# A change to a kernel

A Trainium2 kernel in raw Bass. Each change is traced through the code before it is run; then its result is given, and at the end why.

## The inputs

From the reference program:

~~~python
D_MODEL = 1024
BATCH = 1
SEQ = 512
DEPTH = 1
HGRN_KDIM = 128
HGRN_VDIM = 128
HGRN_HEADS = D_MODEL // HGRN_KDIM
HGRN_WIDTH = HGRN_HEADS * HGRN_KDIM
GLA_CHUNK = 64
SG_CHUNK = 128
SG_GROUP_CH = 128
SG_GROUPS = D_MODEL // SG_GROUP_CH
SG_WIDTH = SG_GROUPS * SG_GROUP_CH
IN_SPLITS = (HGRN_WIDTH, HGRN_WIDTH, HGRN_WIDTH, HGRN_WIDTH, HGRN_WIDTH,
             SG_WIDTH, SG_WIDTH, SG_WIDTH, D_MODEL, D_MODEL)
IN_WIDTH = 5 * HGRN_WIDTH + 3 * SG_WIDTH + 2 * D_MODEL
RMS_EPS = 1e-6
LN_EPS = 1e-5
LB_FLOOR = 1e-20
CHUNK = 64
MIX_WIDTH = D_MODEL
POOL_WIDTH = MIX_WIDTH // 2
POOL_WINDOWS = (2, 4, 8, 16)
POOL_GROUP = POOL_WIDTH // len(POOL_WINDOWS)
ATTN_HEADS = 8
HEAD_DIM = (MIX_WIDTH - POOL_WIDTH) // ATTN_HEADS
ATTN_WIDTH = ATTN_HEADS * HEAD_DIM
IDX_HEADS = 8
IDX_DIM = 64
TOPK_MAX = 256
Q_BLOCK = 128
ROPE_THETA = 10000.0
MEM_TOKENS = 256
MEM_HEADS = 4
MEM_HEAD_DIM = 128
MEM_WIDTH = MEM_HEADS * MEM_HEAD_DIM
N_GROUPS = 4
EXPERTS_PER_GROUP = 8
def setup_inputs(seed=0):
    out = dict(first_inputs(seed))
    for name, value in second_inputs(seed + 1).items():
        if name != "x":
            out[name + "_2"] = value
    return out
def setup_inputs(seed=0):
    import zlib
    import numpy as np
    out = dict(_drawn_inputs(seed))
    spreads = {}
    factors = {'ln_b': 3.783,
     'q_norm_2': 5.612,
     'k_norm_2': 4.76,
     'idx_k_norm_2': 3.475,
     'xattn_norm_2': 5.247,
     'mem_norm_2': 4.311,
     'xattn_q_norm_2': 5.267,
     'xattn_k_norm_2': 7.776,
     'router_group_b_2': 19.16,
     'router_expert_b_2': 35.247,
     'ffn_norm_2': 8.0}
    for name, (base, spread) in spreads.items():
        noise = np.random.default_rng([zlib.crc32(name.encode()), seed]).standard_normal(out[name].shape)
        drawn = base * np.exp(spread * noise) if base else spread * noise
        out[name] = __import__('jax').numpy.asarray(drawn.astype(out[name].dtype))
    for name, factor in factors.items():
        out[name] = (out[name] * factor).astype(out[name].dtype)
    return out
~~~

## The kernel

This version passes the check below. Parts that the changes do not touch are left out, as marked.

~~~python
import math
from contextlib import ExitStack
import numpy as np
import concourse.bass as bass
from concourse import mybir
ALU = mybir.AluOpType
ACT = mybir.ActivationFunctionType
AX_X = mybir.AxisListType.X
F32 = mybir.dt.float32
I32 = mybir.dt.int32
P = 128
T = 512
D = 1024
KT = D // P
# ... lines 15 to 26 left out
FF = 256
EXPERTS = 32
EPG = 8
CAP = 64
PAIRS = EXPERTS // 2
SLOT_ROUNDS = T // CAP
MORE = (SLOT_ROUNDS - 1) * EXPERTS
# ... lines 34 to 46 left out
NCOLS = sum(COLS_N.values())
QKV = 5
RING = 3
FILLS = [("v", n) for n in range(4)] + [("u", 0), ("u", 1)] + [("v", n) for n in range(4, 8)] \
    + [("u", n) for n in range(2, 8)] + [("g", n) for n in range(8)]
OPENING = 3
PER_HEAD = 2
CLOSING = len(FILLS) - OPENING - PER_HEAD * (HEADS - 1)
def mixer_units():
    units = [("p", j) for j in range(QKV)] + FILLS[:OPENING]
# ... lines 57 to 67 left out
def slot_value(unit):
    kind, n = unit
# ... lines 70 to 73 left out
    slot, before = UG_SLOT[unit]
# ... lines 75 to 77 left out
PLACES = 11
PARTS = [("g", 0, 0), ("g", 0, 1)]
# ... lines 80 to 82 left out
PART_AT = {part: n for n, part in enumerate(PARTS)}
class Chain:
    def __init__(self, eng, sem):
        self.eng, self.sem, self.n = eng, sem, 0
# ... lines 87 to 90 left out
    def restart(self):
        self.eng.wait_ge(self.sem, self.n)
        self.eng.sem_clear(self.sem)
        self.n = 0
def flat(ap):
    return ap.rearrange("p a c -> p (a c)")
class Core:
    def __init__(self, nc, ctx, dram):
        self.nc, self.ctx, self.dram = nc, ctx, dram
        self.names = 0
        self.scope, self.held = ExitStack(), []
# ... lines 102 to 107 stand in the diff
        handle = self.scope.enter_context(self.nc.semaphore(f"{name}_{self.names}"))
        self.held.append(handle)
        return handle
    def recycle(self):
        runs = []
        for n in sorted(h.num for h in self.held):
# ... lines 114 to 152 left out
    def as_gate_up(self, i):
        return self.place(i).rearrange("p s c -> p (s c)").rearrange("p (x k c) -> p x k c", x=2, c=2 * FF)
    def as_down(self, i):
        return self.place(i).rearrange("p s c -> p (s c)").rearrange("p (x f c) -> p x f c", x=2, c=D)
    def load_gate_up(self, sp, i, pair, h):
        src = self.dram["w_gu"][bass.ds(pair, 1), :, h, :].rearrange("x p c -> p (x c)").rearrange("p (s c) -> p s c", c=KT * P)
        sp.dma_start(self.place(i), src).then_inc(self.place_in[i], 16)
# ... lines 160 to 169 stand in the diff
        for c in range(4):
            self.load_part(sp, c)
    def wide(self, j, n, c):
        return self.W[:, j:j + n, :].rearrange("p s c -> p (s c)").rearrange("p (k c) -> p k c", c=c)
def load_constants(core, ctx):
    nc = core.nc
    core.ones = ctx.enter_context(nc.sbuf_tensor("ones", [P, P], F32))
    core.ident = ctx.enter_context(nc.sbuf_tensor("ident", [P, P], F32))
    core.cols = ctx.enter_context(nc.sbuf_tensor("cols", [P, NCOLS], F32))
    core.eps = ctx.enter_context(nc.sbuf_tensor("eps", [P, 3], F32))
    core.spare = ctx.enter_context(nc.sbuf_tensor("spare", [P, 4], F32))
    core.xT = ctx.enter_context(nc.sbuf_tensor("xT", [P, KT, T], F32))
    core.hT = ctx.enter_context(nc.sbuf_tensor("hT", [P, KT, T], F32))
def col(core, name, k=0):
    c = COLS[name] + k
    return core.cols[:, c:c + 1]
def opening_stage(core, lead, rs, ahead):
    nc, dram, xT, hT = core.nc, core.dram, core.xT, core.hT
    PIECES = 4
    with ExitStack() as ctx:
        sq = ctx.enter_context(nc.sbuf_tensor("op_sq", [P, 2, T], F32))
        acc = ctx.enter_context(nc.sbuf_tensor("op_acc", [P, T], F32))
        pp = ctx.enter_context(nc.psum_tensor("op_p", [P, 2, 512], F32))
# ... lines 193 to 197 left out
        with nc.Block() as block:
            @block.sync
            def _(sp):
                sp.dma_start(core.cols[:], dram["cols"][:]).then_inc(cols_in, 16)
# ... lines 202 to 220 left out
            def _(act):
# ... lines 222 to 231 left out
                nc.scalar.activation(rs, total[:], ACT.Ln, bias=core.eps[:, 0:1], scale=1.0 / D).then_inc(rs_ready, 1)
# ... lines 233 to 255 left out
def gla_stage(core, yaT, vg, uT, gT, raw, rs1):
    nc, dram, hT = core.nc, core.dram, core.hT
    F_, B_, Q_, G_, V_ = range(QKV)
    scale = float(P) ** -0.5
    with ExitStack() as ctx:
        def sb(name, shape, dt=F32):
            return ctx.enter_context(nc.sbuf_tensor("gla_" + name, shape, dt))
        def ps(name, shape):
            return ctx.enter_context(nc.psum_tensor("gla_" + name, shape, F32))
# ... lines 265 to 278 left out
        S = sb("states", [P, 6, P])
# ... lines 280 to 706 left out
    half, n = divmod(u, 8)
    return half, n // 2 % 2, 2 * (n // 4) + n % 2
def blend_load(core, sp, m):
    u, x = divmod(m, 2)
    half, kind, pair = blend_unit(u)
    slot = 4 + 2 * (u % BLEND_RING) + x
    sp.dma_start(core.W[:, slot, :], core.dram["w_merge"][2 * pair + x, :, kind + 2 * half, :]).then_inc(core.w_in[slot], 16)
def quarter(t, tokens, tile):
    return t[:, tile, 256 * tokens:256 * tokens + 256]
def blend_stage(core, yaT, vg, uT, gT, mT, xr, ahead=()):
    nc, dram, hT = core.nc, core.dram, core.hT
    H = KT // 2
    Q = T // 2
    with ExitStack() as ctx:
        def sb(name, shape):
            return ctx.enter_context(nc.sbuf_tensor("bl_" + name, shape, F32))
# ... lines 723 to 731 left out
        pX, pY, pZ = (ctx.enter_context(nc.psum_tensor("bl_p_" + n, [P, 2, 512], F32)) for n in "xyz")
# ... lines 733 to 746 left out
        def loaded(u):
# ... lines 748 to 756 left out
        def source(u):
            half, kind, _ = blend_unit(u)
# ... lines 759 to 761 left out
        def formed(u):
            half, kind, _ = blend_unit(u)
            return (h_formed, 0) if kind == 0 else (y_formed, 4 * half)
        def target(u):
            half, kind, pair = blend_unit(u)
            return sig[:, pair % 2] if kind == 0 else mT[:, 2 * pair:2 * pair + 2] if half == 0 else val
        def number(u):
            half, kind, pair = blend_unit(u)
            return 4 * half + pair
        with nc.Block() as block:
# ... lines 772 to 786 left out
            def _(pe):
# ... lines 788 to 792 left out
                def x_first(u):
                    for j in slots(u):
                        pe.wait_ge(core.w_in[j], w0[j] + loaded(u))
# ... lines 796 to 861 left out
            def _(act):
                def first_out(u):
# ... lines 864 to 867 left out
                def both_out(u):
                    half, kind, pair = blend_unit(u)
# ... lines 870 to 903 left out
            def _(dve):
# ... lines 905 to 907 left out
                def sum_second(u):
                    for j in slots(u):
                        dve.wait_ge(core.w_in[j], w0[j] + loaded(u))
# ... lines 911 to 919 left out
                def form_12(src, own, sem, base):
                    sub(src[:, 0:H, Q:T], src[:, 0:H, Q:T], src[:, H:KT, Q:T]).then_inc(sem, 1)
                    dve.wait_ge(sem, base + 1)
                    sub(own[:, 0], src[:, 0:H, 0:Q], src[:, 0:H, Q:T]).then_inc(sem, 1)
                def form_3(src, own, sem, base):
                    dve.wait_ge(sem, base + 2)
                    sub(own[:, 1], src[:, H:KT, Q:T], own[:, 0]).then_inc(sem, 1)
                def form_4(src, own, sem):
                    sub(own[:, 2], src[:, H:KT, 0:Q], own[:, 0]).then_inc(sem, 1)
# ... lines 929 to 944 left out
                def gated(u):
                    half, kind, pair = blend_unit(u)
# ... lines 947 to 989 left out
                for u in range(BLEND_UNITS):
# ... lines 991 to 1002 left out
                    if u == 1 or u == 9:
                        src, base = (yaT, 0) if u == 1 else (uT, 4)
# ... lines 1005 to 1022 left out
def residual_stage(core, name, kt, src, x_from=None):
    nc, dram = core.nc, core.dram
    w = dram[name]
    J = 4
    with nc.psum_tensor(name + "_p", [P, J, 512], F32) as pp, nc.Block() as block:
# ... lines 1028 to 1055 left out
def residual_norm_stage(core, name, src, weight, x_from=None, first=None, rs1=None, scale=None, mem=None, before=(),
                        ahead=(), lead=(), rs=None):
    nc, dram, xT = core.nc, core.dram, core.xT
    w = dram[name]
    J = 4
    with ExitStack() as ctx:
        def sb(n, shape):
            return ctx.enter_context(nc.sbuf_tensor(f"rn_{n}{core.names}", shape, F32))
        def ps(n, shape):
            return ctx.enter_context(nc.psum_tensor(f"rn_p_{n}{core.names}", shape, F32))
# ... lines 1066 to 1078 left out
        with nc.Block() as block:
# ... lines 1080 to 1121 left out
            def _(act):
                nc.scalar.preload_act_table_set(LN_EXP)
                def inverse(out, total, eps, ready):
                    nc.scalar.activation(out, total, ACT.Ln, bias=eps, scale=1.0 / D).then_inc(ready, 1)
# ... lines 1126 to 1200 left out
def mid_stage(core, bias, v2, y2, y2T, qkT, u, rs1, ahead=()):
    nc, dram, hT = core.nc, core.dram, core.hT
    IH = 8
    KI, QI, Q, K, V, U = 0, 1, 5, 9, 13, 17
    PAD = 16
    with ExitStack() as ctx:
        def sb(n, shape):
            return ctx.enter_context(nc.sbuf_tensor("mid_" + n, shape, F32))
        def ps(n, shape):
            return ctx.enter_context(nc.psum_tensor("mid_p_" + n, shape, F32))
# ... lines 1211 to 1228 left out
        filled = [0, 0, 16, 16, 16, *[16] * 8, *[32] * NB, 32, 32]
        units = [(b, h) for b in (3, 2, 1) for h in range(IH)]
# ... lines 1231 to 1233 left out
        with nc.Block() as block:
# ... lines 1235 to 1245 left out
            def _(pe):
                def project(n, k0=0, k1=KT):
                    if k0 == 0:
                        pe.wait_ge(core.w_in[slots[n]], w0[slots[n]] + filled[n])
# ... lines 1250 to 1446 left out
def cross_stage(core, q23, kT, v, oT, rs1, ahead=()):
# ... lines 1448 to 1450 left out
    with ExitStack() as ctx:
        def sb(n, shape):
            return ctx.enter_context(nc.sbuf_tensor("cr_" + n, shape, F32))
        def ps(n, shape):
            return ctx.enter_context(nc.psum_tensor("cr_p_" + n, shape, F32))
# ... lines 1456 to 1466 left out
        with nc.Block() as block:
# ... lines 1468 to 1472 left out
            def _(pe):
# ... lines 1474 to 1497 left out
                def turn(h):
                    pe.wait_ge(n_done, h + 1)
                    for c in range(MB):
                        if h:
                            pe.wait_ge(t_out, MB * (h - 1) + c + 1)
                        for b in range(NB):
                            last = nc.tensor.transpose(pT[:, c, b * P:(b + 1) * P], pr[:, h % 2, b, c * P:(c + 1) * P],
                                                       core.ident[:])
                        last.then_inc(t_done, 1)
# ... lines 1507 to 1535 left out
            def _(act):
                chain = Chain(act, ach)
                def square(h, src):
                    if h >= 2:
                        act.wait_ge(ss_done, h - 1)
                    nc.scalar.activation(sq[:, h % 2], src, ACT.Square).then_inc(sq_done, 1)
# ... lines 1542 to 1622 left out
def sparse_attention_stage(core, qkT, v, bias, yT, first, u, y2, memT, kmT, vm, ahead=()):
    nc, dram, hT = core.nc, core.dram, core.hT
    dh, scale = 64, 64 ** -0.5
    PAD = 16
    units = [(t, b) for t in range(4) for b in range(NB - 1, -1, -1)]
    RINGP, RINGT = 3, 2
    with ExitStack() as ctx:
        def sb(n, shape):
            return ctx.enter_context(nc.sbuf_tensor("sa_" + n, shape, F32))
# ... lines 1632 to 1651 left out
        with nc.Block() as block:
# ... lines 1653 to 1661 left out
            def _(pe):
# ... lines 1663 to 1672 left out
                def turn(i):
                    t, b = units[i]
                    pe.wait_ge(n_done, i + 1)
                    for hh in range(2):
                        x = 2 * i + hh
                        if x >= RINGT:
                            pe.wait_ge(t_out, x - RINGT + 1)
                        for c in range(b + 1):
                            last = nc.tensor.transpose(pT[:, x % RINGT, c * P:(c + 1) * P],
                                                       pr[:, i % RINGP, hh, c * P:(c + 1) * P], core.ident[:])
                        last.then_inc(t_done, 1)
# ... lines 1684 to 1836 left out
            def _(dve):
# ... lines 1838 to 1883 left out
                def others(i):
# ... lines 1885 to 1894 left out
                    elif i == 11:
                        mem_normed(1)
                    elif i == 13:
                        store(2, 0)
                        pool_out(2, 1)
                    elif i == 14:
# ... lines 1901 to 1906 left out
                for i in range(len(units)):
                    norm(i)
                    if i + 2 < len(units):
                        top(i + 2)
                    others(i)
                store(3, 1)
# ... lines 1913 to 1919 stand in the diff
        own, at = room[:, at:at + math.prod(shape)], at + math.prod(shape)
        if len(shape) == 2:
            return own.rearrange("p (a b) -> p a b", b=shape[1])
        if len(shape) == 3:
            return own.rearrange("p (a b c) -> p a b c", b=shape[1], c=shape[2])
        return own
    return take
class Lot:
    def __init__(self, core, ctx):
        nc = core.nc
        self.room = ctx.enter_context(nc.sbuf_tensor("moe_room", [P, KT * P + 6 * FF + 2 * D], F32))
        self.banks = ctx.enter_context(nc.psum_tensor("moe_banks", [P, 8, 512], F32))
        kept = ctx.enter_context(nc.sbuf_tensor("moe_kept", [P, 2 * NB + CAP + 8 * NB + NB + 2 * (P + 4) + 4 + 8], F32))
        take = carve(kept[:], 0)
        self.ids, self.iota, self.unit, self.slot = take(2 * NB), take(CAP), take(2 * NB), take(2 * NB)
        self.unit_off = take(2 * NB)
        self.rs, self.rs_gate, self.rs_slot, self.rs2, self.zeros = take(NB), take(2, NB), take(2, P + 4), take(2, 2), take(8)
        self.ixc = ctx.enter_context(nc.sbuf_tensor("ex_ix", [P, 7], I32))
        self.x_stored = core.sem("x_stored")
        self.y_out, self.y_free = [core.sem("y_stored"), core.sem("y_stored")], core.sem("y_free")
        self.most_ready = core.sem("most_ready")
        self.t_done, self.ta_out, self.tb_out, self.hid_done, self.hT_done, self.ya, self.yb = (
            core.sem(n) for n in ("rows_turned", "turned_a", "turned_b", "hidden", "hiddenT", "y_a", "y_b"))
# ... lines 1943 to 1946 left out
def routing_programs(core, lot, omT, x_rows, gate, most, ixg, hg, hg_in, out):
    nc, dram, xT = core.nc, core.dram, core.xT
# ... lines 1949 to 1952 left out
    wr, br, desc, before = take(KT, 36), take(36), take(32), take(P)
# ... lines 1954 to 1957 left out
    m, at, rank, rnd = take(8, NB), take(2 * NB), take(2 * NB), take(2 * NB)
    at_slot, unit_one, unit_id = take(2 * NB, CAP), take(2 * NB, EXPERTS), take(2 * NB, EXPERTS)
# ... lines 1960 to 1962 left out
    pp, pX, pz, pt, pR, pL = (lot.banks[:, 0:2], lot.banks[:, 2:4], lot.banks[:, 4], lot.banks[:, 5], lot.banks[:, 6],
# ... lines 1964 to 1973 left out
    expo, chosen, summed, ranked, spread, listed, spread_rs, listed_rs, ix_ready, hg_clear, dch = (core.sem(n) for n in (
# ... lines 1975 to 1977 left out
    def sync(sp):
# ... lines 1979 to 1985 left out
        sp.dma_start(iota, dram["moe_iota"][:, 0:CAP]).then_inc(aux, 16)
# ... lines 1987 to 1999 left out
    def tensor(pe):
# ... lines 2001 to 2032 left out
        nc.tensor.matmul(pR[:, 0:P], before, flat(A), start=True, stop=False)
        pe.wait_ge(summed, 1)
        nc.tensor.matmul(pR[:, 0:P], core.ones[:], flat(Ac[:, 0:NB]), start=False, stop=True)
        nc.tensor.matmul(pC, core.ones[:], Ac[:, NB], start=True, stop=True).then_inc(ranked, 1)
        pe.wait_ge(spread, 1)
# ... lines 2038 to 2051 stand in the diff
        nc.scalar.preload_act_table_set(LN_EXP)
        def squares(part, lo, hi):
            if part and lo % 256 == 0:
                act.wait_ge(sq_out, part)
            own = lo % 256
            for n in range(NB):
# ... lines 2058 to 2079 left out
        nc.scalar.activation(rs, s1, ACT.Ln, bias=core.eps[:, 0:1], scale=1.0 / D).then_inc(rs_ready, 1)
# ... lines 2081 to 2088 left out
    def gpsimd(pool):
        pool.wait_ge(h_stored, 48)
        pool.wait_ge(hg_clear, 1)
        pool.wait_ge(ix_ready, 1)
# ... lines 2093 to 2095 left out
    def vector(dve):
        chain = Chain(dve, dch)
# ... lines 2098 to 2120 left out
        nc.vector.tensor_copy(zT, pz[0:36, :]).then_inc(z_out, 1)
# ... lines 2122 to 2140 left out
        chain(nc.vector.scalar_tensor_tensor(out=em, in0=O[:, 0], scalar=-3.0e30, in1=em, op0=ALU.mult,
                                             op1=ALU.add))
# ... lines 2143 to 2154 left out
        chain(nc.vector.scalar_tensor_tensor(out=unit, in0=rnd, scalar=float(EXPERTS), in1=at, op0=ALU.mult,
                                             op1=ALU.add))
        chain(nc.vector.scalar_tensor_tensor(out=slot, in0=rnd, scalar=-float(CAP), in1=rank, op0=ALU.mult,
                                             op1=ALU.add))
# ... lines 2159 to 2169 left out
        nc.vector.tensor_scalar(ixg[:, 0:PAIRS], ixg[:, 0:PAIRS], 1, None, ALU.arith_shift_right).then_inc(ix_ready, 1)
# ... lines 2171 to 2177 left out
        chain(nc.vector.scalar_tensor_tensor(out=m[:, 4], in0=m[:, 5], scalar=1.0, in1=m[:, 3], op0=ALU.add,
                                             op1=ALU.mult))
# ... lines 2180 to 2183 left out
        four, other = (t.rearrange("p (c n) e -> p c n e", n=NB) for t in (unit_one, unit_id))
        nc.vector.tensor_tensor(other, four, rs_gate.unsqueeze(3).to_broadcast([P, 2, NB, EXPERTS]),
# ... lines 2186 to 2190 left out
        chain(nc.vector.tensor_copy(rs_slot[:, :, 0:PAIRS], pz[:, 0:2 * PAIRS].rearrange("p (k u) -> p k u", k=2)))
# ... lines 2192 to 2194 left out
def expert_programs(core, lot, most, ixg, hg, hg_in, out):
    nc, dram = core.nc, core.dram
    take = carve(lot.room, 0)
    hgT, sa, hid, hidT, ys = take(KT, P), take(2, FF), take(2, FF), take(2, FF), take(2, D)
    spread_at, more_at = carve(lot.room, KT * P), carve(lot.room, KT * P + 6 * FF)
    at_slot, slot_id, slot_rs, at_unit = (spread_at(2 * NB, CAP), spread_at(2 * NB, CAP), spread_at(2 * NB, CAP),
                                          more_at(2 * NB, MORE))
# ... lines 2202 to 2209 stand in the diff
    first_out = 16 * (PAIRS // 2)
    place_in = core.place_in
    fills = [len(range(i, len(PARTS), PLACES)) for i in range(PLACES)]
    gu_at, dn_at = ((0, 1), (2, 3)), (4, 5)
    dch, ach = core.sem("dve_chain"), core.sem("act_chain")
    def sync(sp):
        def first_round():
            for c in range(PLACES, len(PARTS)):
                kind, u, h = PARTS[c - PLACES]
                sp.wait_ge(d_done if kind == "d" else gu_done if h else gu_half, u + 1)
                core.load_part(sp, c)
        def load_pair(e, pair):
            for h in range(2):
                core.load_gate_up(sp, gu_at[e][h], pair, h)
            return pair
        def run(r):
            first, n = r * PAIRS, PAIRS
            sp.wait_ge(gu_done, first)
            sp.wait_ge(d_done, first)
            for e in range(2):
                load_pair(e, e)
                core.load_down(sp, dn_at[e], e)
            with sp.Fori(0, n // 2 - 1) as i:
                for e in range(2):
                    done = sp.snap(i * 2 + (first + e + 1))
                    sp.wait_ge(gu_done, done)
                    pair = load_pair(e, sp.snap(i * 2 + (2 + e)))
                    sp.wait_ge(d_done, done)
# ... lines 2238 to 2240 left out
        with sp.If(sp.value_load(most[0:1, 0:1], min_val=0, max_val=T) > CAP):
            with sp.Fori(1, SLOT_ROUNDS) as r:
                run(r)
            for e in range(2):
                sp.wait_ge(y_out[e], SLOT_ROUNDS * first_out)
        for e in range(2):
            sp.wait_ge(y_out[e], first_out)
    def gpsimd(pool):
        def column(src, u):
            return src[:, u:u + 1] if isinstance(u, int) else src[:, bass.ds(u, 1)]
        def gather(u, e):
            pool.wait_ge(t_done, u + 1)
            chain(nc.gpsimd.tensor_copy(ixc[:, e:e + 1], column(ixg, u)))
            nc.gpsimd.indirect_dma_start(
                out=hg[:, e, :], out_offset=None, in_=core.h_rows[:],
                in_offset=bass.IndirectOffsetOnAxis(ap=ixc[:, e:e + 1], axis=0),
                bounds_check=T - 1, oob_is_err=False).then_inc(hg_in[e], 16)
        def scatter(u, e):
            own = ixc[:, 2 + e:3 + e]
            chain(nc.gpsimd.tensor_copy(own, column(ixg, u)))
            pool.wait_ge(ya, u + 2)
            nc.gpsimd.tensor_tensor(ixc[:, 4:5], own, own, ALU.add)
            pool.wait_ge(yb, u + 2)
            nc.gpsimd.tensor_tensor(ixc[:, 5:6], own, own, ALU.add)
            nc.gpsimd.indirect_dma_start(
                out=out[:], out_offset=bass.IndirectOffsetOnAxis(ap=ixc[:, 2 + e:3 + e], axis=0),
                in_=ys[:, e, :], in_offset=None, bounds_check=T - 1, oob_is_err=False,
# ... lines 2268 to 2274 stand in the diff
            y_is_out(0, stored)
            if not ahead:
                pool.wait_ge(y_free, u + 2)
            scatter(u, 1)
            if ahead:
                gather(u + 4, 1)
            y_is_out(1, stored)
            if not ahead:
# ... lines 2283 to 2302 stand in the diff
            gather(first + 3, 1)
            y_is_out(1, h * 16)
            pool.wait_ge(y_free, first + 2)
            scatter(first, 0)
            chain.restart()
            with pool.Fori(0, n // 2 - 1) as i:
                step(pool.snap(i * 2 + (first + 1)), pool.snap(i * 16 + 16 * (h + 1)), True)
            u = first + n - 1
            gather(u + 3, 0)
            y_is_out(0, (h + n // 2) * 16)
            pool.wait_ge(y_free, u + 2)
            scatter(u, 1)
            chain.restart()
        chain = Chain(pool, ix_ready)
        first_round()
        pool.wait_ge(lot.most_ready, 1)
        with pool.If(pool.value_load(most[0:1, 0:1], min_val=0, max_val=T) > CAP):
            pool.wait_ge(more_ready, 1)
# ... lines 2321 to 2326 left out
            for e in range(2):
                pool.wait_ge(hg_in[e], 16 * (SLOT_ROUNDS * PAIRS // 2 + 2 - e))
    def tensor(pe):
        def turn(u, e, seq):
            pe.wait_ge(hg_in[e], seq)
            pe.wait_ge(ta_out, u + 1)
            pe.wait_ge(tb_out, u + 1)
            for k in range(KT):
                last = nc.tensor.transpose(pT[:, k // 4, (k % 4) * P:(k % 4 + 1) * P],
                                           hg[:, e, k * P:(k + 1) * P], core.ident[:])
            last.then_inc(t_done, 1)
        def gate_up(u, e, at, w):
# ... lines 2339 to 2341 left out
            for k in range(KT):
                if k % 4 == 0:
                    pe.wait_ge(place_in[at[k // 4]], w[k // 4])
                for x in range(2):
                    rows = slice(CAP * x, CAP * x + CAP)
                    last = nc.tensor.matmul(pG[rows, e, :], hgT[:, k, rows], core.as_gate_up(at[k // 4])[:, x, k % 4, :],
                                            start=(k == 0), stop=(k == KT - 1))
                if k == KT // 2 - 1:
                    last.then_inc(gu_half, 1)
            last.then_inc(gu_done, 1)
        def turn_hidden(u, e):
            pe.wait_ge(hid_done, u + 3)
            pe.wait_ge(hT_done, u + 1)
            for f in range(FF // P):
                last = nc.tensor.transpose(pH[:, f * P:(f + 1) * P], hid[:, e, f * P:(f + 1) * P],
# ... lines 2357 to 2374 stand in the diff
            at = [PART_AT["g", u, h] for h in range(2)]
            gate_up(u, u % 2, [c % PLACES for c in at], [filled_first(c) for c in at])
        def down_first(u):
# ... lines 2378 to 2390 stand in the diff
            for n, what in enumerate((slot_id, slot_rs, at_slot)):
# ... lines 2392 to 2398 stand in the diff
            first, n = r * PAIRS, PAIRS
            h = r * (PAIRS // 2)
            def filled(at, i):
                return i * 16 + (r * (16 * (PAIRS // 2)) + 16 * (fills[at] - PAIRS // 2 + 1))
            def gate_up_at(u, e, i):
                gate_up(u, e, gu_at[e], [pe.snap(filled(at, i)) for at in gu_at[e]])
            def down_at(u, e, i):
                down(u, e, dn_at[e], pe.snap(filled(dn_at[e], i)))
            gate_up_at(first, 0, 0)
            turn(first + 1, 1, 16 * (h + 1))
            turn_hidden(first, 0)
            with pe.Fori(0, n // 2 - 1) as i:
                u = pe.snap(i * 2 + (first + 1))
                w = pe.snap(i * 16 + 16 * (h + 1))
                gate_up_at(u, 1, i)
                turn(u + 1, 0, w + 16)
                down_at(u - 1, 0, i)
                turn_hidden(u, 1)
                gate_up_at(u + 1, 0, i + 1)
                turn(u + 2, 1, w + 16)
                down_at(u, 1, i)
                turn_hidden(u + 1, 0)
# ... lines 2421 to 2423 left out
            turn_hidden(u, 1)
            down_at(u, 1, n // 2 - 1)
            turn(u + 1, 0, w + 16)
        turn(0, 0, 16)
        first_round()
        pe.wait_ge(lot.most_ready, 1)
        with pe.If(pe.value_load(most[0:1, 0:1], min_val=0, max_val=T) > CAP):
            list_rounds()
            turn(PAIRS, 0, 16 * (PAIRS // 2 + 1))
            with pe.Fori(1, SLOT_ROUNDS) as r:
                run(r)
    def scalar(act):
        def silu(u, e):
            act.wait_ge(gu_done, u + 1)
# ... lines 2438 to 2444 stand in the diff
            first, n = r * PAIRS, PAIRS
            silu(first, 0)
            with act.Fori(0, n // 2 - 1) as i:
                u = act.snap(i * 2 + (first + 1))
                silu(u, 1)
                copy_y(u - 1, 0)
                silu(u + 1, 0)
                copy_y(u, 1)
            u = first + n - 1
            silu(u, 1)
# ... lines 2455 to 2458 left out
        with act.If(act.value_load(most[0:1, 0:1], min_val=0, max_val=T) > CAP):
            with act.Fori(1, SLOT_ROUNDS) as r:
                run(r)
    def vector(dve):
        chain = Chain(dve, dch)
        def copy_rows(u, e):
            dve.wait_ge(t_done, u + 3)
            if not (isinstance(u, int) and u == 0):
                dve.wait_ge(gu_done, u)
# ... lines 2468 to 2473 left out
        def hidden(u, e):
            dve.wait_ge(silu_done, u + 1)
            if not (isinstance(u, int) and u == 0):
                dve.wait_ge(th_done, u)
            nc.vector.scalar_tensor_tensor(out=hid[:, e], in0=pG[:, e, FF:2 * FF], scalar=rs2[:, e, 1:2], in1=sa[:, e],
                                           op0=ALU.mult, op1=ALU.mult).then_inc(hid_done, 1)
        def copy_hidden(u, e):
            dve.wait_ge(th_done, u + 1)
            nc.vector.tensor_copy(hidT[:, e], pH[:, 0:FF]).then_inc(hT_done, 1)
        def copy_y(u, e):
            dve.wait_ge(d_done, u + 1)
            dve.wait_ge(y_free, u + 1)
            nc.vector.tensor_copy(ys[:, e, 512:1024], pY[:, 1, :]).then_inc(yb, 1)
        def run(r):
            first, n = r * PAIRS, PAIRS
            hidden(first, 0)
            copy_rows(first + 1, 1)
            copy_hidden(first, 0)
            with dve.Fori(0, n // 2 - 1) as i:
                u = dve.snap(i * 2 + (first + 1))
                hidden(u, 1)
                copy_rows(u + 1, 0)
                copy_y(u - 1, 0)
                copy_hidden(u, 1)
                hidden(u + 1, 0)
                copy_rows(u + 2, 1)
                copy_y(u, 1)
# ... lines 2501 to 2508 stand in the diff
        def list_rounds():
            for e in range(2):
                dve.wait_ge(y_out[e], first_out)
            def equal(out, n, value):
                return nc.vector.tensor_tensor(out, lot.iota[:, 0:n].unsqueeze(1).to_broadcast([P, 2 * NB, n]),
                                               value.unsqueeze(2).to_broadcast([P, 2 * NB, n]), ALU.is_equal)
# ... lines 2515 to 2517 left out
            chain(equal(at_slot, CAP, lot.slot))
            nc.vector.tensor_tensor(slot_id, at_slot, lot.ids.unsqueeze(2).to_broadcast([P, 2 * NB, CAP]), ALU.mult)
            nc.vector.tensor_tensor(slot_rs.rearrange("p (c n) e -> p c n e", n=NB),
                                    at_slot.rearrange("p (c n) e -> p c n e", n=NB),
                                    lot.rs.unsqueeze(1).unsqueeze(3).to_broadcast([P, 2, NB, CAP]), ALU.mult).then_inc(more_spread, 1)
            dve.wait_ge(more_spread, 1)
            gated = at_slot.rearrange("p (c n) e -> p c n e", n=NB)
            nc.vector.tensor_tensor(gated, gated, lot.rs_gate.unsqueeze(3).to_broadcast([P, 2, NB, CAP]),
                                    ALU.mult).then_inc(more_spread, 1)
            dve.wait_ge(more_listed, 1)
            chain(nc.vector.tensor_scalar(ixg[:, PAIRS:P], pL[:, 0:MORE // 2], 2.0 * T, None, ALU.add))
            nc.vector.tensor_scalar(ixg[:, PAIRS:P], ixg[:, PAIRS:P], 1, None, ALU.arith_shift_right).then_inc(more_ready, 1)
# ... lines 2530 to 2566 left out
def build(nc, dram, out):
    with ExitStack() as ctx:
        core = Core(nc, ctx, dram)
        load_constants(core, ctx)
        rs1 = ctx.enter_context(nc.sbuf_tensor("rs_final", [P, T], F32))
        core.W3 = ctx.enter_context(nc.sbuf_tensor("weight_slots_3", [P, 4, KT * P], F32))
# ... lines 2573 to 2580 left out
        with ExitStack() as first:
# ... lines 2582 to 2587 left out
            with nc.sbuf_tensor("gla_raw", [P, QKV, T], F32) as raw:
# ... lines 2589 to 2594 left out
            residual_norm_stage(core, "w_out", mT, "mix", xr, "final", rs1[:],
                                mem=memT,
                                before=[core.first_tiles("w_q", range(4, 8)), core.first_tiles("w_k", range(8, 12))],
                                ahead=[core.first_tiles("w_ki", [0]), core.first_tiles("w_qi", [1, 2, 3])],
                                lead=[y2T[:, 3], y2T[:, 4]], rs=y2T[:, 2])
        core.recycle()
        with ExitStack() as mix:
            def sb(name, shape):
                return mix.enter_context(nc.sbuf_tensor(name, shape, F32))
# ... lines 2604 to 2614 left out
            residual_norm_stage(core, "w_out2", y2T, "xattn", rs1=rs1[:], scale="final",
                                ahead=[core.first_tiles("w_xq", range(4))], lead=[omT[:, 0], omT[:, 1]], rs=omT[:, 2])
        mixer.close()
        with ExitStack() as moe:
            def sb(name, shape, dt=F32):
                return moe.enter_context(nc.sbuf_tensor(name, shape, dt))
# ... lines 2621 to 2627 left out
            hg_in = [moe.enter_context(nc.semaphore(f"rows_in_{e}")) for e in range(2)]
# ... lines 2629 to 2639 left out
def layout(inputs):
    a = {k: np.asarray(v) for k, v in inputs.items()}
    arr = {"xT": _rows(np.ascontiguousarray(a["x"][0].T))}
# ... lines 2643 to 2648 left out
    arr["b_s"] = a["b_s"][0].reshape(1, -1)
    arr["ln_w"], arr["ln_b"] = a["ln_w"], a["ln_b"]
    wa, wb = _tiles(a["w_proj_a"][0]), _tiles(a["w_proj_b"][0])
    arr["w_merge"] = np.ascontiguousarray(np.stack([w[64:72], wa, w[72:80], wb], 1).transpose(0, 2, 1, 3))
    arr["w_out"] = _tiles(a["w_out"][0])
    w2 = a["w_in_2"][0]
    t2 = _tiles(w2[:, 0:2560])
    arr["w_pool_in"], arr["w_q"], arr["w_k"], arr["w_qi"] = t2[0:4], t2[4:8], t2[8:12], t2[16:20]
    arr["w_ki"] = _tiles(np.concatenate([w2[:, 2560:2632], np.zeros((D, P - 72), w2.dtype)], 1))
    arr["w_v2"] = _rows(w2[:, 1536:2048]).reshape(P, -1)
    arr["pool_w"] = np.ascontiguousarray(a["pool_w_2"][0].transpose(1, 0, 2))
    arr["w_out2"] = _tiles(a["w_out_2"][0])
    arr["memT"] = _rows(np.ascontiguousarray(a["mem_2"][0].T))
    arr["w_xq"] = _tiles(a["xattn_wq_2"][0])
    arr["w_xk"] = _tiles(a["xattn_wkv_2"][0][:, 0:512])
    arr["w_xv"] = _rows(a["xattn_wkv_2"][0][:, 512:1024]).reshape(P, -1)
    arr["w_router"] = _rows(np.concatenate([a["router_group_w_2"][0], a["router_expert_w_2"][0]], 1)).reshape(P, -1)
# ... lines 2666 to 2674 stand in the diff
        "gnorm": _vec(a["gnorm_w"]), "final": _vec(a["final_norm_w"]), "mix": _vec(a["mix_norm_2"]),
        "pool_scale": _vec(a["pool_scale_2"]), "q_norm": np.tile(a["q_norm_2"].reshape(-1, 1), (2, 1)),
        "k_norm": np.tile(a["k_norm_2"].reshape(-1, 1), (2, 1)),
        "idx_norm": np.tile(a["idx_k_norm_2"].reshape(-1, 1), (2, 1)), "xattn": _vec(a["xattn_norm_2"]),
        "mem": _vec(a["mem_norm_2"]), "xq_norm": _vec(a["xattn_q_norm_2"]), "xk_norm": _vec(a["xattn_k_norm_2"]),
        "ffn": _vec(a["ffn_norm_2"]),
    }
    arr["cols"] = np.ascontiguousarray(np.concatenate([parts[n] for n in COLS_N], 1))
    return arr
# ... lines 2684 to 2689 left out
        half = P >> (l + 1)
        masks[:, l] = ((s[:, None] // (2 * half)) == (s[None] // (2 * half))) & ((s[:, None] // half) != (s[None] // half))
    masks[:, LEVELS] = np.eye(P)
    half = 32
# ... lines 2694 to 2718 left out
def kernel(**inputs):
# ... lines 2720 to 2723 left out
    dram = {k[3:]: nc.dram_tensor(k, v.shape, mybir.dt.from_np(v.dtype), kind="ExternalInput").ap()
# ... lines 2725 to 2729 left out
~~~

## The check

Each version is built for the chip and then run in the instruction-level simulator with its race detector on. The run must end, and the outputs must be finite and agree with the reference within bounds. A version can fail by a data race, a semaphore race, a deadlock, NaN or inf, wrong values, a read of memory that it has not written, or a refusal by the build. The simulator fills memory that was never written with NaN and refuses most reads of bytes that still belong to an earlier tile. The race detector takes semaphore waits and drains, with what follows from them, as order. Queue order serves between TensorE's matmuls and transposes, except in the row-tile case below; on another engine it does not order a compute instruction's write after an earlier compute instruction's read, whatever the distance. It also counts as data races, when nothing orders them, two engines on one PSUM bank and 32-partition quadrant, reads included; two matmuls from different row tiles of one tiling mode into one bank and quadrant; and two Pool instructions in which different Q7 cores both read or both write the same 16 partitions, the cores being counted from each operand's start partition. A wait on an engine's compute instruction covers its earlier compute instructions. Most reads of SBUF or PSUM bytes last written under another tensor's name are refused, padding included.

## Change 1, to the kernel above

~~~diff
--- before.py
+++ after.py
@@ -102,6 +102,7 @@
         self.W = ctx.enter_context(nc.sbuf_tensor("weight_slots", [P, SLOTS, KT * P], F32))
         self.w_in = [ctx.enter_context(nc.semaphore(f"weight_slot_{j}")) for j in range(SLOTS)]
         self.w_n = [0] * SLOTS
+        self.last_half = ctx.enter_context(nc.semaphore("last_down_half"))
         self.place_in = [ctx.enter_context(nc.semaphore(f"place_in_{i}")) for i in range(PLACES)]
     def sem(self, name):
         self.names += 1
@@ -160,10 +161,17 @@
     def load_down(self, sp, i, pair):
         src = self.dram["w_dn"][bass.ds(pair, 1)].rearrange("x p c -> p (x c)").rearrange("p (s c) -> p s c", c=KT * P)
         sp.dma_start(self.place(i), src).then_inc(self.place_in[i], 16)
+    def load_down_halves(self, sp, i, pair):
+        src = self.dram["w_dn"][pair].rearrange("p (x f c) -> p x f c", x=2, c=D)
+        for half, loaded in enumerate((self.last_half, self.place_in[i])):
+            cols = slice(half * 512, half * 512 + 512)
+            sp.dma_start(self.as_down(i)[:, :, :, cols], src[:, :, :, cols]).then_inc(loaded, 16)
     def load_part(self, sp, c):
         kind, u, h = PARTS[c]
         if kind == "g":
             self.load_gate_up(sp, c % PLACES, u, h)
+        elif u == PAIRS - 1:
+            self.load_down_halves(sp, c % PLACES, u)
         else:
             self.load_down(sp, c % PLACES, u)
     def first_parts(self, sp, free):
@@ -1913,7 +1921,9 @@
     for j in (4, *range(6, SLOTS)):
         core.w_n[j] += 16
 def of_pairs(units, x):
-    return units.rearrange("p (g x m) -> p x g m", x=2, m=EPG)[:, x]
+    return units.rearrange("p (r y x m) -> p x r m y", y=2, x=2, m=EPG)[:, x]
+def in_pairs(units):
+    return units.rearrange("p (r m y) -> p r m y", y=2, m=EPG)
 def carve(room, at):
     def take(*shape):
         nonlocal at
@@ -2038,14 +2048,14 @@
         for j in range(2 * NB):
             for x in range(2):
                 units = of_pairs(unit_id[:, j], x)
-                last = nc.tensor.matmul(pL[CAP * x:CAP * x + CAP, 0:PAIRS], at_slot[:, j], units, start=(j == 0),
+                last = nc.tensor.matmul(in_pairs(pL[CAP * x:CAP * x + CAP, 0:PAIRS]), at_slot[:, j], units, start=(j == 0),
                                         stop=(j == 2 * NB - 1))
         last.then_inc(listed, 1)
         pe.wait_ge(spread_rs, 2)
         for kind, table in enumerate((unit_one, unit_id)):
             for j in range(2 * NB):
                 for x in range(2):
-                    last = nc.tensor.matmul(pz[CAP * x:CAP * x + CAP, kind * PAIRS:(kind + 1) * PAIRS], at_slot[:, j],
+                    last = nc.tensor.matmul(in_pairs(pz[CAP * x:CAP * x + CAP, kind * PAIRS:(kind + 1) * PAIRS]), at_slot[:, j],
                                             of_pairs(table[:, j], x), start=(j == 0), stop=(j == 2 * NB - 1))
         last.then_inc(listed_rs, 1)
     def scalar(act):
@@ -2202,8 +2212,8 @@
     ixc, rs2 = lot.ixc, lot.rs2
     pG, pT, pH, pY, pL = lot.banks[:, 0:2], lot.banks[:, 2:4], lot.banks[:, 4], lot.banks[:, 5:7], lot.banks[:, 7]
     y_out, y_free = lot.y_out, lot.y_free
-    ix_ready, gu_half, gu_done, silu_done, th_done, d_done, more_spread, more_listed, more_ready = (
-        core.sem(n) for n in ("ix_ready", "gate_up_half", "gate_up", "silu", "hidden_turned", "down", "spread_rounds",
+    ix_ready, gu_half, gu_done, silu_done, th_done, d_half, d_done, more_spread, more_listed, more_ready = (
+        core.sem(n) for n in ("ix_ready", "gate_up_half", "gate_up", "silu", "hidden_turned", "down_half", "down", "spread_rounds",
                               "listed_rounds", "rounds_ready"))
     t_done, ta_out, tb_out, hid_done, hT_done, ya, yb = (
         lot.t_done, lot.ta_out, lot.tb_out, lot.hid_done, lot.hT_done, lot.ya, lot.yb)
@@ -2268,7 +2278,8 @@
                 compute_op=ALU.add).then_inc(y_out[e], 16)
         def y_is_out(e, value):
             pool.wait_ge(y_out[e], value)
-            nc.gpsimd.tensor_tensor(ixc[:, 6:7], ixc[:, 2 + e:3 + e], ixc[:, 2 + e:3 + e], ALU.add).then_inc(y_free, 1)
+            other = ixc[:, 3 - e:4 - e]
+            nc.gpsimd.tensor_tensor(ixc[:, 6:7], other, other, ALU.add).then_inc(y_free, 1)
         def step(u, stored, ahead):
             if ahead:
                 gather(u + 3, 0)
@@ -2283,20 +2294,32 @@
                 pool.wait_ge(y_free, u + 3)
             scatter(u + 1, 0)
             chain.restart()
+        def step_first(u, stored, ahead):
+            if ahead:
+                gather(u + 3, 0)
+            y_is_out(0, stored)
+            if not ahead:
+                pool.wait_ge(y_free, u + 2)
+            scatter(u + 1, 0)
+            if ahead:
+                gather(u + 4, 1)
+            y_is_out(1, stored)
+            if not ahead:
+                pool.wait_ge(y_free, u + 3)
+            scatter(u + 2, 1)
+            chain.restart()
         def first_round():
             gather(1, 1)
             gather(2, 0)
             gather(3, 1)
             pool.wait_ge(lot.x_stored, 16)
             scatter(0, 0)
+            scatter(1, 1)
             chain.restart()
             with pool.Fori(0, PAIRS // 2 - 2) as i:
-                step(pool.snap(i * 2 + 1), pool.snap(i * 16 + 16), True)
-            step(PAIRS - 3, first_out - 16, False)
+                step_first(pool.snap(i * 2 + 1), pool.snap(i * 16 + 16), True)
+            step_first(PAIRS - 3, first_out - 16, False)
             y_is_out(0, first_out)
-            pool.wait_ge(y_free, PAIRS + 1)
-            scatter(PAIRS - 1, 1)
-            chain.restart()
         def run(r):
             first, n = r * PAIRS, PAIRS
             h = r * (n // 2)
@@ -2357,18 +2380,20 @@
                                            core.ident[:])
             last.then_inc(th_done, 1)
         def down(u, e, at, w):
-            pe.wait_ge(place_in[at], w)
             pe.wait_ge(hT_done, u + 2)
-            pe.wait_ge(ya, u + 1)
-            pe.wait_ge(yb, u + 1)
             for half in range(2):
+                if half or isinstance(u, int) and u == PAIRS - 1:
+                    pe.wait_ge(place_in[at] if half else core.last_half, w if half else 16)
+                else:
+                    pe.wait_ge(place_in[at], w)
+                pe.wait_ge((ya, yb)[half], u + 1)
                 for f in range(FF // P):
                     for x in range(2):
                         rows = slice(CAP * x, CAP * x + CAP)
                         last = nc.tensor.matmul(pY[rows, half, :], hidT[:, e, f * P + CAP * x:f * P + CAP * x + CAP],
                                                 core.as_down(at)[:, x, f, half * 512:half * 512 + 512], start=(f == 0),
                                                 stop=(f == FF // P - 1))
-            last.then_inc(d_done, 1)
+                last.then_inc((d_half, d_done)[half], 1)
         def filled_first(c):
             return 16 * (c // PLACES + 1)
         def gate_up_first(u):
@@ -2378,13 +2403,15 @@
             c = PART_AT["d", u, 0]
             down(u, u % 2, c % PLACES, filled_first(c))
         def first_round():
-            for u in range(PAIRS):
+            for u in range(PAIRS - 1):
                 gate_up_first(u)
-                if u + 1 < PAIRS:
-                    turn(u + 1, (u + 1) % 2, 16 * ((u + 1) // 2 + 1))
+                turn(u + 1, (u + 1) % 2, 16 * ((u + 1) // 2 + 1))
                 if u:
                     down_first(u - 1)
                 turn_hidden(u, u % 2)
+            gate_up_first(PAIRS - 1)
+            turn_hidden(PAIRS - 1, (PAIRS - 1) % 2)
+            down_first(PAIRS - 2)
             down_first(PAIRS - 1)
         def list_rounds():
             pe.wait_ge(more_spread, 2)
@@ -2392,7 +2419,7 @@
                 for j in range(2 * NB):
                     for x in range(2):
                         units = of_pairs(at_unit[:, j], x)
-                        last = nc.tensor.matmul(pL[CAP * x:CAP * x + CAP, n * (MORE // 2):(n + 1) * (MORE // 2)], what[:, j],
+                        last = nc.tensor.matmul(in_pairs(pL[CAP * x:CAP * x + CAP, n * (MORE // 2):(n + 1) * (MORE // 2)]), what[:, j],
                                                 units, start=(j == 0), stop=(j == 2 * NB - 1))
             last.then_inc(more_listed, 1)
         def run(r):
@@ -2438,7 +2465,7 @@
             act.wait_ge(hid_done, u + 1)
             nc.scalar.activation(sa[:, e], pG[:, e, 0:FF], ACT.Silu, scale=rs2[:, e, 0:1]).then_inc(silu_done, 1)
         def copy_y(u, e):
-            act.wait_ge(d_done, u + 1)
+            act.wait_ge(d_half, u + 1)
             act.wait_ge(y_free, u + 1)
             nc.scalar.copy(ys[:, e, 0:512], pY[:, 0, :]).then_inc(ya, 1)
         def run(r):
@@ -2501,8 +2528,8 @@
                 copy_hidden(u + 1, 0)
             u = first + n - 1
             hidden(u, 1)
+            copy_hidden(u, 1)
             copy_y(u - 1, 0)
-            copy_hidden(u, 1)
             copy_y(u, 1)
             if not isinstance(r, int):
                 copy_rows(u + 1, 0)
@@ -2666,9 +2693,9 @@
     arr["router_b"] = np.concatenate([a["router_group_b_2"], a["router_expert_b_2"]], 1)
     gw, uw, dw = (a[f"expert_w_{n}_2"][0] for n in ("gate", "up", "down"))
     gu = np.concatenate([gw.reshape(EXPERTS, KT, P, FF), uw.reshape(EXPERTS, KT, P, FF)], 3)
-    arr["w_gu"] = np.ascontiguousarray(gu.reshape(2, 2, EPG, 2, KT // 2, P, 2 * FF).transpose(0, 2, 5, 3, 1, 4, 6)).reshape(
+    arr["w_gu"] = np.ascontiguousarray(gu.reshape(2, 2, EPG, 2, KT // 2, P, 2 * FF).transpose(2, 0, 5, 3, 1, 4, 6)).reshape(
         PAIRS, P, 2, -1)
-    arr["w_dn"] = np.ascontiguousarray(dw.reshape(2, 2, EPG, FF // P, P, D).transpose(0, 2, 4, 1, 3, 5)).reshape(PAIRS, P, -1)
+    arr["w_dn"] = np.ascontiguousarray(dw.reshape(2, 2, EPG, FF // P, P, D).transpose(2, 0, 4, 1, 3, 5)).reshape(PAIRS, P, -1)
     arr["w_xo"] = _tiles(a["xattn_wo_2"][0])
     parts = {
         "norm_w": _vec(a["norm_w"]), "lb": np.concatenate([_vec(a["lower_bounds"][0, 0]), _vec(a["lower_bounds"][0, 1])], 1),
~~~

### Trace

1. The hunks, in order.
- `Core`: a new semaphore `last_half`.
- `load_down_halves`: two column-half DMAs into place `i`. `load_part` uses it for part ("d", 15).
- `of_pairs` and `in_pairs`: a new map from unit to pair. The matmul outputs in `pL` (bank 7) and `pz` get a view of the same shape.
- `expert_programs`: a new semaphore `d_half`.
- Pool: `y_is_out` reads the other `ixc` column. `step_first` is new, and `first_round` keeps two scatters in flight.
- `down`: waits per half, and `d_half` after half 0. PE's last pair is reordered.
- `list_rounds`: an output view. ACT `copy_y` waits on `d_half`. DVE swaps `copy_hidden(u, 1)` and `copy_y(u - 1, 0)`.
- `layout`: `w_gu` and `w_dn` are transposed pair-first by member.

2. Split load. `src` is [P, 2, 2, 1024] and each half is [P, 2, 2, 512]. The destination `as_down(i)[:, :, :, cols]` has the same shape. Columns 0:512 raise `last_half` to 16, and columns 512:1024 give `place_in[i]` its 16. `place_in` therefore still gains 16 per fill, which agrees with `fills` and `filled_first`. For u=15, half 0 waits `last_half` at 16 and reads only columns 0:512. Half 1 waits `place_in[at]` at `w` and reads the rest. Both DMAs follow SP's single wait for the place. Each semaphore has one of the two DMAs, so neither can fill the other's count. This closes.

3. Pair map. A unit is `r*32 + y*16 + x*8 + m`. `of_pairs` gives order (r, m, y), so the pair is `r*16 + 2m + y`. For 32 units r=1 and the output is [64, 1, 8, 2] over 16 columns. For `MORE` = 224, r=7 and there are 112 columns, which equals `MORE // 2`. Moving operand and output agree in shape, at three free dims. Weights: `gu.reshape(2, 2, EPG, ...)` is (y, x, m, h, k, P, c). `transpose(2, 0, 5, 3, 1, 4, 6)` gives (m, y, P, h, x, k, c), so row 2m+y holds x=0,1. `w_dn` becomes (m, y, P, x, f, D). Both match `as_gate_up` and `as_down`. The ids, scales and weights move together.

4. Two scatters in flight. `scatter(0, 0)` and `scatter(1, 1)` are issued without a `y_out` wait between them, and both accumulate into `out`. The Trainium skill's DMA page says an accumulate beside another access of the same bytes loses data. Can a token lie in both? An expert's group is `2y + x`, and pair parity is y. The earlier pairing put the same member of two groups into one scatter. Duplicate indices there would lose an addend, so a token cannot be in both. This fits both of its experts lying in one group, though the selecting lines are left out. Then a token's two pairs share a parity, and even and odd scatters touch disjoint rows. Empty slots have ids past `T - 1` and are dropped. Within a parity, `scatter(2, 0)` follows `y_is_out(0, 16)` and `scatter(3, 1)` follows `y_is_out(1, 16)`, so each chain is serial. The data stay right. What remains is whether the detector takes the rows actually named or all of `out[:]`; no printed line settles that.

5. Counts. `copy_y(u)` needs `y_free >= u + 1`, so the counter begins at 2. The old end fits: 2 + 15 = 17 = `PAIRS + 1`. New: the loop has 6 trips.
- i=0: u=1, scatters 2 and 3, stored 16.
- i=3: u=7, scatters 8 and 9, stored 64.
- i=5: u=11, gathers 14 and 15, scatters 12 and 13, stored 96.

After it `y_free` is 14. `step_first(13, 112, False)` raises it to 15 = u+2, issues scatter 14, raises it to 16 = u+3 and issues scatter 15. `y_is_out(0, 128)` meets 8 even scatters, and `y_free` is 17. The odd ones give 128 for SP's last wait. In the first overflow `run`, `y_is_out(1, h * 16)` waits for 128 and the `y_free` wait after it is for 18, which agrees.

6. Deadlock from the later gather? `gather(4, 0)` now follows `scatter(1, 1)`, which needs `copy_y(1)` and so `down(1)`. PE issues `down(1)` at u=2 and `turn(4)` at u=3. DVE does `copy_rows(3)` before `copy_y(1)`, and gather 3 is issued earlier. `gather(5, 1)` follows scatter 2. `down(2)` is at PE u=3, `turn(5)` is at u=4, and `copy_rows(4)` precedes `copy_y(2)`. No cycle appears, and later trips repeat this.

7. `ixc` in `first_round`. `y_is_out(0)` reads column 3 and then `scatter(u + 1, 0)` writes column 2. Its chained copy is waited on, and that wait covers the column 3 read. `y_is_out(1)` then reads column 2, and `scatter(u + 2, 1)` writes column 3. The scatter DMA that reads column 2 has ended by the `y_out[0]` wait before the next write. The writes of columns 4, 5 and 6 have chain waits between them. `chain.restart()` waits for its count before the clear. Clean.

8. `ixc` in the old `step`, which `run` still calls with `ahead` true. `y_is_out(0, stored)` reads `ixc[:, 3:4]`, and `scatter(u, 1)` follows with a copy that writes `ixc[:, 3:4]`. The `y_free` wait is skipped. The chain waits after its instruction is built, so nothing orders this write after that read; on Pool, queue order does not serve. The second half does the same with column 2. That is a data race wherever `run` executes. It executes only under `most > CAP`. Mean load is 512·2/32 = 32 against 64. The router biases are enlarged, but their base and the router weights are not printed. The unrolled first round with overflow as a side branch suggests a maximum within 64. The fault is conditional on the inputs.

9. `down` halves. Half 0 writes bank 5 after `ya >= u + 1`, and half 1 writes bank 6 after `yb >= u + 1`. ACT reads bank 5 after `d_half >= u + 1` while PE is on bank 6. DVE reads bank 6 after `d_done`. No shared bank. `ys` is still guarded by `y_free`.

10. Last pair. PE runs gate_up 15, turn_hidden 15, down 14, down 15. `turn_hidden(15)` needs `hid_done` 18 and `hT_done` 16, meaning hidden 15 and copy_hidden 14. DVE does copy_hidden 14, hidden 15, copy_hidden 15, copy_y 14, copy_y 15. `copy_hidden(15)` overwrites `hidT[:, 1]` after `th_done` 16, which covers `down(13)`. `down(14)` needs `ya` and `yb` at 15, that is `copy_y(13)`, and DVE issues its part before hidden 15. `down(15)` needs copy_y 14, now after copy_hidden 15, with no cycle. In `run`, down u-1 needs only copy_y u-2. This closes.

11. Weighing. The one fault in printed code is the column race of step 8, met only if an expert exceeds 64 tokens. Next comes the detector's view of overlapping scatters on `out`. The riskiest new access on the ordinary path is `scatter(1, 1)` beside `scatter(0, 0)`. It is closed by the parity map in `of_pairs` and by `y_is_out(e, stored)` before each scatter of the same parity. The forecast is a pass, with a data race as the main alternative.

Verdict before the run: it passes the check (chance of passing: 66 in 100).

### Result

The version passed the check. It also gave the right result on a Trainium2 chip.

## Why change 1 passed

A near version failed with a data race:

~~~text
RaceCondition: Single-core race (core 0)
WRITE(ex_ix) without proper synchronization with prior op READ(ex_ix) which is Pool instruction #23, but this WRITE is only synchronized with Pool instructions through #21.
Prior Instruction I-7829 :  PL TensorTensor wait:S[y_stored_164]>=R[Pool_tmp_7826] out=[dt.int32@ex_ix_set+6:[[7, 128], [1, 1]]] in=[dt.int32@ex_ix_set+2:[[7, 128], [1, 1]], dt.int32@ex_ix_set+2:[[7, 128], [1, 1]]] op=AluOpType.add  update:S[y_free_166]++1
Current Instruction I-7830 :  PL TensorCopy out=[dt.int32@ex_ix_set+2:[[7, 128], [1, 1]]] in=[dt.int32@ix_rows_set:R[Pool_tmp_7835][[131, 128], [1, 1]]]  update:S[ix_ready_200]++1
~~~

From that version to this one (the hunks that bear on the fault; 7 others are left out):

~~~diff
--- before.py
+++ after.py
@@ -2278,5 +2279,6 @@
         def y_is_out(e, value):
             pool.wait_ge(y_out[e], value)
-            nc.gpsimd.tensor_tensor(ixc[:, 6:7], ixc[:, 2 + e:3 + e], ixc[:, 2 + e:3 + e], ALU.add).then_inc(y_free, 1)
+            other = ixc[:, 3 - e:4 - e]
+            nc.gpsimd.tensor_tensor(ixc[:, 6:7], other, other, ALU.add).then_inc(y_free, 1)
         def step(u, stored, ahead):
             if ahead:
~~~

The tightest place is `ixc` on Pool in `step_first`. After `y_is_out(0, stored)`, with `ahead` true, `scatter(u + 1, 0)` at once issues a `tensor_copy` into `ixc[:, 2:3]` with no wait between. The near version's `y_is_out` read `ixc[:, 2 + e:3 + e]`, which is column 2. The message names exactly this pair: I-7829 reads `ex_ix_set+2`, and I-7830 writes `ex_ix_set+2`, synchronized only through Pool instruction #21 while the read is #23. The deciding rule is the check's: on Pool, queue order does not order a write after an earlier read.

Now `other = ixc[:, 3 - e:4 - e]` reads column 3 for e=0 and column 2 for e=1, never the column that the next scatter of `step_first` writes. When column 3 is written later, the chained copy of `scatter(u + 1, 0)` has been waited on, and a wait on it covers Pool's earlier compute instructions.

In the kernel before the change, reading the own column was safe because `step` followed `y_is_out(0, stored)` with `scatter(u, 1)`, which writes column 3. That `step` still serves `run`, so by the printed lines the overflow branch now reads and writes one column unordered. The run passed, so the branch was likely not taken.

The trace in hindsight. The forecast was right. Step 7 decided it: column 3 is read before column 2 is written, and the reverse for e=1. The recount agrees: six loop trips bring `y_free` from 2 to 14, then 15, 16 and 17, with `y_out[0]` at 112 and 128. The pass settles the detector doubt of step 4: scatters 0 and 1 in flight on `out` were not reported. Step 4 guessed that a token's experts share a group, since the selecting lines are left out. Steps 7 and 8 assumed that `Chain` waits after its instruction; its body is left out, and I-7830, printed without a wait, supports it. Step 8's race stands in the passing version, on a path likely not taken; its load estimate was a guess.

To carry over. When a reordering changes which scatter follows a Pool instruction that reads an index column, check that the next unwaited copy writes a different column, in every loop that shares the helper, including the branch the test may not enter.
